# A change to a kernel

A Trainium2 kernel in Tile for eight cores. Each change is traced through the code before it is run; then its result is given, and at the end why.

## The inputs

From the reference program:

~~~python
D_MODEL = 1024
BATCH = 1
SEQ = 2048
DEPTH = 1
N_MIXERS = 4
MIXER_WIDTH = D_MODEL // 4
D_MIX = N_MIXERS * MIXER_WIDTH
SGU_HEADS = 4
SGU_CHUNK = 128
S5_GROUP = 16
S5_GROUPS = MIXER_WIDTH // S5_GROUP
S5_STATE = 64
S5_DT_MIN = 1e-3
S5_DT_MAX = 1e-1
LRU_HEADS = 4
LRU_CONV = 4
LRU_C = 8.0
FOX_HEADS = 4
FOX_HEAD_DIM = MIXER_WIDTH // FOX_HEADS
ATTN_BLOCK = 128
D_FF = 4 * D_MODEL
RMS_EPS = 1e-6
D_IN_PROJ = 8 * MIXER_WIDTH + FOX_HEADS
kernel_name = "hybrid_parallel_heads_sgu_s5_rglru_fox"
_first_inputs = setup_float32
_narrow_inputs = setup_float32
~~~

The reference program's inputs, by name, type and shape, before any split over the cores:

~~~text
x: bfloat16 [1, 2048, 1024]
norm1_g: bfloat16 [1, 1024]
w_in: bfloat16 [1, 1024, 2052]
sgu_norm_g: bfloat16 [1, 256]
sgu_w: bfloat16 [1, 4, 128, 128]
sgu_b: bfloat16 [1, 4, 128]
s5_lambda_re: bfloat16 [1, 16, 64]
s5_lambda_im: bfloat16 [1, 16, 64]
s5_log_dt: bfloat16 [1, 16]
s5_b_re: bfloat16 [1, 16, 64, 16]
s5_b_im: bfloat16 [1, 16, 64, 16]
s5_c_re: bfloat16 [1, 16, 16, 64]
s5_c_im: bfloat16 [1, 16, 16, 64]
s5_d: bfloat16 [1, 256]
s5_glu_w: bfloat16 [1, 256, 256]
s5_glu_b: bfloat16 [1, 256]
lru_conv_w: bfloat16 [1, 4, 256]
lru_conv_b: bfloat16 [1, 256]
lru_wa: bfloat16 [1, 4, 64, 64]
lru_ba: bfloat16 [1, 4, 64]
lru_wx: bfloat16 [1, 4, 64, 64]
lru_bx: bfloat16 [1, 4, 64]
lru_lambda: bfloat16 [1, 256]
fox_fgate_b: bfloat16 [1, 4]
mix_norm_g: bfloat16 [1, 1024]
w_out: bfloat16 [1, 1024, 1024]
norm2_g: bfloat16 [1, 1024]
w_mlp_in: bfloat16 [1, 1024, 4096]
w_mlp_out: bfloat16 [1, 4096, 1024]
final_g: bfloat16 [1024]
~~~

## The kernel

This version passes the check below. Parts that the changes do not touch are left out, as marked.

~~~python
import numpy as np
import ml_dtypes
import concourse.bass as bass
from concourse import mybir
from concourse.libnrt import PhysicalAddress, get_dma_mask_from_physical, logical_to_physical_core_id
BF = mybir.dt.bfloat16
F32 = mybir.dt.float32
AF = mybir.ActivationFunctionType
ALU = mybir.AluOpType
AX = mybir.AxisListType
EIGHT = ("core_a", "core_b", "hbm")
G8 = [list(range(8))]
EPS = 1e-6
NEG = -1.0e30
TWO_PI = 6.2831850
ONE2 = float(np.uint32(0x3F803F80).view(np.float32))
def input_shard_spec():
    return {
        "x": (None, EIGHT, None),
        "s5_lambda_re": (None, EIGHT, None),
        "s5_lambda_im": (None, EIGHT, None),
        "s5_log_dt": (None, EIGHT),
        "s5_b_re": (None, EIGHT, None, None),
        "s5_b_im": (None, EIGHT, None, None),
        "s5_c_re": (None, EIGHT, None, None),
        "s5_c_im": (None, EIGHT, None, None),
        "s5_d": (None, EIGHT),
    }
def _tables():
# ... lines 30 to 41 left out
    for r in range(8):
        a, b = (tri, full) if r // 4 == 0 else (zero, tri)
        masks[r] = np.concatenate([a, b, a.T, b.T], axis=1)
    grid = np.concatenate([np.arange(17), 16 * np.arange(128)]).astype(np.float32)
    grid = np.broadcast_to(grid, (128, 145)).copy()
    return ident, onehot, masks.astype(bf), grid
class Lazy:
    def __init__(self, make, parent=None):
        self.make, self.parent, self.real = make, parent, None
    def get(self):
        if self.real is None:
            self.real = self.make() if self.parent is None else self.make(self.parent.get())
        return self.real
    def __getitem__(self, key):
        return Lazy(lambda t: t[key], self)
    def __getattr__(self, name):
        if name not in ("rearrange", "unsqueeze", "broadcast_to", "bitcast"):
            raise AttributeError(name)
        return lambda *a, **k: Lazy(lambda t: getattr(t, name)(*a, **k), self)
    def root(self):
        return self if self.parent is None else self.parent.root()
def real(x):
    return x.get() if isinstance(x, Lazy) else x
class Pools:
    def __init__(self, pool, rotate):
        self.pool, self.rotate = pool, rotate
    def tile(self, shape, dt, **kw):
        def make():
            if kw.get("bufs", 1) == 2:
                return self.pool.tile(shape, dt, name=kw["name"], tag=self.rotate(kw["tag"]))
            return self.pool.tile(shape, dt, **kw)
        t = Lazy(make)
        t.tag, t.bufs = kw.get("tag"), kw.get("bufs", 1)
        return t
class Step:
    def __init__(self, eng, run, outs, ins, name, func=None):
        self.eng, self.run, self.outs, self.ins, self.name, self.func = eng, run, outs, ins, name, func
        self.result = None
class Steps:
    def __init__(self, warm):
        self.steps, self.warm = [], warm
    def add(self, eng, run, outs=(), ins=(), name="", func=None):
        self.steps.append(Step(eng, run, list(outs), list(ins), name, func))
        return self.steps[-1]
    def issue(self, order):
        before = None
        for i in order if order is not None else range(len(self.steps)):
            if i < 0:
                self.warm(i, i != before)
            else:
                st = self.steps[i]
                st.result = st.run()
            before = i
class Engine:
    def __init__(self, steps, eng, name):
        self._steps, self._eng, self._name = steps, eng, name
    def __getattr__(self, op):
        def call(*a, **k):
            def run():
                return getattr(self._eng, op)(*[real(x) for x in a], **{n: real(x) for n, x in k.items()})
            outs = [x for x in a[:1]] + [k[n] for n in ("accum_out",) if n in k]
            ins_ = [x for x in a[1:]] + [x for n, x in k.items() if n != "accum_out"]
            func = next((str(x) for x in a if isinstance(x, AF)), None)
            return self._steps.add(self._name, run, outs, ins_, op, func)
        return call
ORDER = [
# ... lines 108 to 137 left out
LAST = None
def kernel(tc, ins, outs):
    global LAST
    nc = tc.nc
    V, S, T, P, SY = nc.vector, nc.scalar, nc.tensor, nc.gpsimd, nc.sync
# ... lines 143 to 149 left out
    with es:
# ... lines 151 to 153 left out
        sb = mixs.enter_context(tc.sbuf_pool(name="mix", bufs=1))
# ... lines 155 to 160 left out
        def rotate(tag):
            turn[tag] = 1 - turn.get(tag, 1)
            return "%s%d" % (tag, turn[tag])
        def mm(shape, dt=F32, name="mm"):
            return psM.tile(shape, dt, name=name, tag=rotate("mm"))
        def sm(shape, dt=F32, name="sm"):
            return psS.tile(shape, dt, name=name, tag="sm")
        def st(shape, dt=F32, name="st"):
            return psA.tile(shape, dt, name=name, tag=rotate("st"))
        def pt_(shape, dt=F32, name="pt"):
            return psB.tile(shape, dt, name=name, tag=rotate("pt"))
        def po_(shape, dt=F32, name="po"):
            return psO.tile(shape, dt, name=name, tag="po")
        man = es.enter_context(tc.manual_schedule(engines={mybir.EngineType.PE, mybir.EngineType.DVE, mybir.EngineType.Activation, mybir.EngineType.SP}))
        chain = []
        def dep(later, earlier):
            tc.add_manual_dep(later.ins, earlier.ins.name,
                              mybir.DependencyInfo(mybir.DependencyClass.Sync, mybir.DependencyReason.DATA),
                              reason="pace")
        def paced(out, in_, depth=3, after=None):
            i = SY.dma_start(out, in_)
            if len(chain) >= depth:
                dep(i, chain[-depth])
            if after is not None:
                dep(i, after)
            chain.append(i)
            return i
        def flat(ap):
            return ap.flatten()
        xt = pers.tile([128, 2, 1024], BF, name="xt")
# ... lines 191 to 193 left out
        ident = pers.tile([128, 128], BF, name="ident")
        S.dma_start(ident[:], ident_d[:])
        grow = sb.tile([8, 128], BF, name="grow")
        S.dma_start(grow[:], flat(ins["norm1_g"][:]).rearrange("(r f) -> r f", f=128))
        lre = sb.tile([128, 1], BF, name="lre")
        lim = sb.tile([128, 1], BF, name="lim")
        ldt = sb.tile([128, 1], BF, name="ldt")
        grid = sb.tile([128, 145], F32, name="grid")
        w_in = ins["w_in"][0].rearrange("(k p) n -> p k n", p=128)
        win = winp.tile([128, 8, 2052], BF, name="win")
        for k4 in range(2):
            SY.dma_start(ldt[64 * k4:64 * k4 + 64, :], ins["s5_log_dt"][0:1, k4:k4 + 1].broadcast_to([64, 1]))
            lo, hi = ((1792, 2052), (1536, 1792))[k4]
            paced(win[:, :, lo:hi], w_in[:, :, lo:hi])
            if k4 == 0:
                SY.dma_start(lim[:], flat(ins["s5_lambda_im"][:]).unsqueeze(1))
                SY.dma_start(grid[:], grid_d[:])
        SY.dma_start(lre[:], flat(ins["s5_lambda_re"][:]).unsqueeze(1))
        bfb = sb.tile([128, 4], BF, name="bfb")
        lamc = sb.tile([128, 2], BF, name="lamc")
        braw = sb.tile([128, 2, 16], BF, name="braw")
        craw = sb.tile([32, 2, 2, 64], BF, name="craw")
        drow = sb.tile([32, 1], BF, name="drow")
        oneh = pers.tile([128, 24], F32, name="oneh")
# ... lines 218 to 228 left out
        ]
        for lo, hi in ((1280, 1536), (768, 1024), (512, 768), (1024, 1280), (0, 256), (256, 512)):
            paced(win[:, :, lo:hi], w_in[:, :, lo:hi])
            for _ in range(3):
                if small:
                    SY.dma_start(*small.pop(0))
        NV = 36
        vrow = sb.tile([NV, 128], BF, name="vrow")
# ... lines 237 to 242 left out
        masks = sb.tile([128, 512], BF, name="masks")
        SY.dma_start(masks[:], masks_d[bass.ds(pid, 1), :, :].rearrange("o p f -> (o p) f"))
        wg = sb.tile([128, 2, 2, 128], BF, name="wg")
        P.memset(wg[:], 0.0)
        for j, n in enumerate(("lru_wa", "lru_wx")):
            for hh in range(2):
                SY.dma_start(wg[64 * hh:64 * hh + 64, j, :, 64 * hh:64 * hh + 64],
                             ins[n][0].rearrange("(t e) i j -> e i t j", e=2)[hh])
        sgw = sb.tile([128, 4, 128], BF, name="sgw")
        SY.dma_start(sgw[:], ins["sgu_w"][0].rearrange("h t s -> t h s"))
        sgg = sb.tile([128, 256], BF, name="sgg")
        SY.dma_start(sgg[:], ins["sgu_norm_g"][0:1, :].broadcast_to([128, 256]))
        glw = sb.tile([128, 2, 256], BF, name="glw")
        SY.dma_start(glw[:], ins["s5_glu_w"][0].rearrange("(k p) n -> p k n", p=128))
        glb = sb.tile([1, 256], BF, name="glb")
        SY.dma_start(glb[:], ins["s5_glu_b"][0:1, :])
        onec = pers.tile([128, 1], F32, name="onec")
        V.memset(onec[:], 1.0)
        mhalf = pers.tile([128, 2], F32, name="mhalf")
        V.memset(mhalf[:], -0.5)
        onesb = pers.tile([128, 128], BF, name="onesb")
        V.memset(onesb[:], 1.0)
        triu = sb.tile([128, 128], BF, name="triu")
        P.affine_select(triu[:], onesb[:], [[1, 128]], ALU.is_ge, 0.0, base=0, channel_multiplier=-1)
        kaug = sb.tile([98, 8, 256], BF, name="kaug")
        qaug = sb.tile([98, 8, 128], BF, name="qaug")
        vaug = sb.tile([128, 8, 2, 80], BF, name="vaug")
        ust = sb.tile([128, 2052], BF, name="ust")
        mx = sb.tile([128, 8, 4], F32, name="mx")
        s5s = sb.tile([128, 2, 130], BF, name="s5s")
        P.memset(vaug[:, :, :, 64:65], 1.0)
        gt = sb.tile([128, 16, 32], BF, name="gt")
        ca = sb.tile([128, 2, 17, 32], BF, name="ca")
        wst = sb.tile([128, 2, 16, 32], BF, name="wst")
        bbb = sb.tile([128, 2, 32], BF, name="bbb")
# ... lines 278 to 283 left out
        def warm(kind, new):
            if new:
                wps[kind] = (po_, sm, mm, st, pt_)[-1 - kind]([128, 256], F32, "wps")
            w = real(wps[kind])
            T0.matmul(w[:], lhsT=onesb[:], rhs=onesb[:].unsqueeze(1).broadcast_to([128, 2, 128]), start=True, stop=True)
        steps = Steps(warm)
        LAST = steps
        T0, V0, S0, P0, sb0 = T, V, S, P, sb
        T, V, S, P = (Engine(steps, e, n) for e, n in ((T, "PE"), (V, "DVE"), (S, "ACT"), (P, "POOL")))
        sb = Pools(sb0, rotate)
        def lazy_ps(f, tag, bufs):
            def tile(shape, dt=F32, name=tag):
                t = Lazy(lambda: f(shape, dt, name))
                t.tag, t.bufs = "ps_" + tag, bufs
                return t
            return tile
        ps0 = (mm, sm, st, pt_, po_)
        mm, sm, st, pt_, po_ = (lazy_ps(f, n, c) for f, n, c in ((mm, "mm", 2), (sm, "sm", 1), (st, "st", 2), (pt_, "pt", 2), (po_, "po", 1)))
        def exchange(stream, outs_, sends):
            def run():
                o = [real(x) for x in outs_]
                with tc.collective(replica_groups=G8, shared_outs=o, sems=1, stream=stream) as cc:
                    inc = 0
                    for dst, src, kw in sends:
                        inc += cc.remote_dma_broadcast_einops(real(dst), real(src), remote_sem=cc.sems[0], **kw)
                    cc.wait_inc(cc.sems[0], inc, acquire=o)
            return steps.add("CC", run, list(outs_), [x for _, x, _ in sends], stream)
        junk = pers.tile([128, 1024], BF, name="junk")
        junk2 = sb.tile([128, 256], BF, name="junk2")
        hx = sb.tile([128, 2, 1024], BF, name="hx", tag="hx")
        def rstd(ssn, n, name):
            r = sb.tile([128, n], F32, name=name + "_r")
            V.tensor_scalar(r[:], ssn, EPS, None, ALU.add)
            P.tensor_tensor(r[:], r[:], mhalf[:, 0:n], ALU.pow)
            return r
        def f32copy(src, shape, name):
            t = sb.tile(shape, F32, name=name)
            V.tensor_copy(t[:], src)
            return t
        ss1 = sb.tile([128, 4], F32, name="ss1")
# ... lines 324 to 327 left out
        for b in range(2):
            r = sb.tile([128, 1], F32, name="n1%d_r" % b)
            V.scalar_tensor_tensor(r[:], ss1[:, 2 * b:2 * b + 1], EPS, ss1[:, 2 * b + 1:2 * b + 2], ALU.add, ALU.add)
            P.tensor_tensor(r[:], r[:], mhalf[:, 0:1], ALU.pow)
            r1.append(r)
        r1p = [s for s in steps.steps if s.eng == "POOL"][-1]
        def clear(tile):
            def run():
                i = P0.memset(tile[:], 0.0)
                tc.add_manual_dep(i.ins, r1p.result.ins.name,
                                  mybir.DependencyInfo(mybir.DependencyClass.NoSync, mybir.DependencyReason.DATA), reason="after norm1")
                return i
            steps.add("POOL", run, [tile[:]], [r1[1][:]], "memset")
# ... lines 341 to 343 left out
        dtt = sb.tile([128, 1], F32, name="dtt")
# ... lines 345 to 347 left out
        g1 = sb.tile([128, 8], F32, name="g1")
        V.tensor_copy(g1[:], pg1[:])
        thp = sb.tile([128, 1], F32, name="thp")
        V.tensor_scalar(thp[:], limf[:], dtt[:], 1.0 / (2.0 * np.pi), ALU.mult, ALU.mult)
        tph = sb.tile([128, 2, 145], F32, name="tph")
# ... lines 353 to 355 left out
        rnd = sb.tile([128, 2, 145], F32, name="rnd")
        MAGIC = 12582912.0
# ... lines 358 to 361 left out
        sc = sb.tile([128, 2, 145], F32, name="sc")
        S.activation(sc[:], tph[:], AF.Sin, scale=TWO_PI)
        hT = sb.tile([128, 8, 256], BF, name="hT")
        for b in range(2):
            for half in range(2):
                pt = (st if half == 0 else pt_)([128, 4, 128], BF, name="pt")
                for k in range(4):
                    kk = half * 4 + k
                    T.transpose(pt[:, k, :], hx[:, b, kk * 128:kk * 128 + 128], ident[:])
                if half == 0:
                    g = g1[:, half * 4:half * 4 + 4].unsqueeze(2).broadcast_to([128, 4, 128])
                    V.tensor_tensor(hT[:, half * 4:half * 4 + 4, b * 128:b * 128 + 128], pt[:], g, ALU.mult)
                else:
                    for k in range(4):
                        kk = half * 4 + k
                        S.mul(hT[:, kk, 128 * b:128 * b + 128], pt[:, k, :], g1[:, kk:kk + 1])
        lref = f32copy(lre[:], [128, 1], "lref")
        xdt = sb.tile([128, 1], F32, name="xdt")
        V.tensor_tensor(xdt[:], lref[:], dtt[:], ALU.mult)
        magt = sb.tile([128, 17], F32, name="magt")
        S.activation(magt[:], grid[:, 0:17], AF.Exp, scale=xdt[:])
        den = sb.tile([128, 1], F32, name="den")
# ... lines 384 to 388 left out
        fyl = sb.tile([128, 10], F32, name="fyl")
        V.tensor_copy(fyl[:, 8:10], lamc[:])
        fy = fyl[:, 0:8].rearrange("p (b h) -> p b h", b=2)
        src_k = sb.tile([64, 2, 4, 256], BF, name="src_k")
        src_q = sb.tile([64, 2, 4, 128], BF, name="src_q")
        src_v = sb.tile([128, 2, 4, 2, 64], BF, name="src_v")
        def proj(lo):
            pk = mm([128, 256], name="pk")
            for k in range(8):
                T.matmul(pk[:], lhsT=win[:, k, lo:lo + 128], rhs=hT[:, k, :], start=k == 0, stop=k == 7)
            return pk
        def do_k(t):
            pk = proj(1536 + 128 * t)
            for hh in range(2):
                half = pk[64 * hh:64 * hh + 64, :]
                if t == 0:
                    S.copy(src_k[:, :, hh, :], half.unsqueeze(1).broadcast_to([64, 2, 256]))
                else:
                    V.tensor_copy(src_k[:, 0, 2 + hh, :], half)
            if t == 1:
                V.tensor_copy(src_k[:, 1, 2:4, :], src_k[:, 0, 2:4, :])
        def do_v(b):
            pvv = mm([128, 260], name="pvv")
            for k in range(8):
                T.matmul(pvv[:], lhsT=hT[:, k, 128 * b:128 * b + 128], rhs=win[:, k, 1792:2052], start=k == 0, stop=k == 7)
            V.tensor_tensor(fy[:, b, :], pvv[:, 256:260], bfb[:], ALU.add)
            pv4 = pvv[:, 0:256].rearrange("p (h c) -> p h c", h=4)
            V.tensor_copy(src_v[:, 0, :, b, :], pv4)
            return pv4
        def do_q(t):
            pq = proj(1280 + 128 * t)
            for hh in range(2):
                src = pq[64 * hh:64 * hh + 64, :].rearrange("p (b f) -> p b f", b=2)
                if t == 1:
                    V.tensor_scalar(src_q[:, :, 2 * t + hh, :], src, 0.125, None, ALU.mult)
                else:
                    S.mul(src_q[:, :, 2 * t + hh, :], src, 0.125)
        pvA = do_v(0)
        pvB = do_v(1)
        fa = sb.tile([128, 10], F32, name="fa")
        V.scalar_tensor_tensor(fa[:], fyl[:], -1.0, fyl[:], ALU.mult, ALU.max)
        fm = sb.tile([128, 10], F32, name="fm")
        V.tensor_scalar(fm[:], fyl[:], -1.0, 0.0, ALU.mult, ALU.max)
        fe = sb.tile([128, 10], F32, name="fe")
        S.activation(fe[:], fa[:], AF.Exp, scale=-1.0)
        fl = sb.tile([128, 10], F32, name="fl")
# ... lines 435 to 439 left out
        ar = sb.tile([128, 17], F32, name="ar")
        ai = sb.tile([128, 17], F32, name="ai")
# ... lines 442 to 444 left out
        fspl = sb.tile([128, 10], F32, name="fspl")
        V.tensor_tensor(fspl[:], fm[:], fl[:], ALU.add)
        fp3 = sb.tile([128, 3, 8], BF, name="fp3")
        frem = sb.tile([128, 2, 8], F32, name="frem")
# ... lines 449 to 457 left out
        pcum = po_([128, 2, 8], name="pcum")
        for c, w in enumerate((triu, onesb)):
            for j in range(3):
                T.matmul(pcum[:, c, :], lhsT=w[:], rhs=fp3[:, j, :], start=j == 0, stop=j == 2)
        fcum = sb.tile([128, 16], F32, name="fcum")
        ftot = sb.tile([128, 4], F32, name="ftot")
# ... lines 464 to 466 left out
        fall = sb.tile([128, 8, 4], F32, name="fall")
# ... lines 468 to 470 left out
        nre = sb.tile([128, 1], F32, name="nre")
        V.tensor_scalar(nre[:], ar[:, 1:2], -1.0, None, ALU.add)
        fac = sb.tile([128, 4], F32, name="fac")
# ... lines 474 to 478 left out
        bb = sb.tile([128, 2, 16], F32, name="bb")
        btmp = sb.tile([128, 2, 16], F32, name="btmp")
# ... lines 481 to 484 left out
        def halves():
            for g in range(2):
                yield slice(64 * g, 64 * g + 64), slice(16 * g, 16 * g + 16)
        def cmul(dst, base, n, negate_im, E, tname):
            t = [sb.tile([128, 17, 16], F32, name="cm%d" % j, tag=tname[j]) for j in range(4)]
# ... lines 490 to 496 left out
            E.tensor_tensor(t[3][:, 0:n, :], aib, bre, ALU.mult)
            for pp, cs in halves():
                E.tensor_tensor(dst[pp, 0, 0:n, cs], t[0][pp, 0:n, :], t[1][pp, 0:n, :], ALU.subtract)
                if negate_im:
                    V.scalar_tensor_tensor(dst[pp, 1, 0:n, cs], t[2][pp, 0:n, :], -1.0, t[3][pp, 0:n, :], ALU.mult, ALU.subtract)
                else:
                    E.tensor_tensor(dst[pp, 1, 0:n, cs], t[2][pp, 0:n, :], t[3][pp, 0:n, :], ALU.add)
        cmul(wst, bb, 16, False, P, ("tau", "ix", "la", "ti"))
        cz = sb.tile([128, 2, 16], F32, name="cz")
        for pp, cs in halves():
            V.tensor_copy(cz[pp], pct[pp, :, cs])
        do_q(0)
        cmul(ca, cz, 17, True, V, ("ca0", "ca1", "ca2", "ca3"))
        fmask = sb.tile([128, 8, 4], F32, name="fmask")
        foff = sb.tile([128, 4], F32, name="foff")
        V.tensor_tensor(fmask[:], fall[:], oneh[:, 8:16].unsqueeze(2).broadcast_to([128, 8, 4]), ALU.mult)
        V.tensor_reduce(foff[:], fmask[:].rearrange("p r h -> p h r"), AX.X, ALU.add)
        ncc = sb.tile([128, 2, 4], F32, name="ncc")
        V.tensor_tensor(ncc[:], fcum[:, 0:8].rearrange("p (b h) -> p b h", b=2), foff[:].unsqueeze(1).broadcast_to([128, 2, 4]), ALU.add)
        c3 = sb.tile([128, 2, 2, 4, 3], BF, name="c3")
        rem1 = sb.tile([128, 2, 4], F32, name="rem1")
        rem2 = sb.tile([128, 2, 4], F32, name="rem2")
        def dup(t):
            return t[:].unsqueeze(2).broadcast_to([128, 2, 2, 4])
# ... lines 521 to 525 left out
        do_q(1)
        for pp, cs in halves():
            V.tensor_copy(bbb[pp, :, cs], bb[pp])
        cx = sb.tile([128, 2, 260], BF, name="cx")
        hsrc = sb.tile([128, 2, 4], BF, name="hsrc")
# ... lines 531 to 534 left out
        hall = sb.tile([128, 8, 2, 4], BF, name="hall")
# ... lines 536 to 538 left out
        src_c = sb.tile([24, 256], BF, name="src_c")
# ... lines 540 to 549 left out
        src_u = sb.tile([32, 8, 256], BF, name="src_u")
        for t in range(2):
            pu = proj(512 + 128 * t)
            for s_ in range(4):
                if t == 1:
                    V.tensor_copy(src_u[:, 4 * t + s_, :], pu[32 * s_:32 * s_ + 32, :])
                else:
                    S.copy(src_u[:, 4 * t + s_, :], pu[32 * s_:32 * s_ + 32, :])
        exchange("u", [ust[:]], [(ust[32 * q:32 * q + 32, q:q + 2048], src_u[:], dict(rearrange="R a S f -> S a (R f)")) for q in range(4)])
        pv = po_([128, NV], BF, name="pv")
        T.transpose(pv[:], vrow[:], ident[0:NV, 0:NV])
        vt = pers.tile([128, NV], F32, name="vt")
        V.tensor_copy(vt[:], pv[:])
        wT = sb.tile([128, 2, 4, 128], BF, name="wT")
        for c in range(2):
            pw = (sm if c == 0 else po_)([128, 4, 128], BF, name="pw")
            for m in range(4):
                T.transpose(pw[:, m, :], wst[:, c, 12 - 4 * m:16 - 4 * m, :].rearrange("p a b -> p (a b)"), ident[:])
            S.copy(wT[:, c], pw[:])
        drf = f32copy(drow[:], [32, 1], "drf")
        ddiag = sb.tile([32, 32], BF, name="ddiag")
# ... lines 571 to 575 left out
        gtm = sb.tile([32, 16, 32], BF, name="gtm")
# ... lines 577 to 579 left out
        rho = sb.tile([128, 128], F32, name="rho")
        V.tensor_copy(rho[:], magt[:, 16:17].broadcast_to([128, 128]))
        sp2 = sb.tile([128, 4], F32, name="sp2")
        V.tensor_scalar(sp2[:, 0:2], fspl[:, 8:10], 2.0, None, ALU.mult)
        V.tensor_scalar(sp2[:, 2:4], fspl[:, 8:10], -4.0, None, ALU.mult)
        hb = sb.tile([128, 4], F32, name="hb")
        V.tensor_scalar(hb[:], vt[:, BA:BA + 4], 0.5, None, ALU.mult)
        cdiag = sb.tile([128, 4, 2, 128], BF, name="cdiag")
# ... lines 588 to 591 left out
        src_o = sb.tile([128, 8, 64], BF, name="src_o")
        gate = []
        def s_chunk(i, c0):
            tot = (2 * i + 2) * 128
            cw = min(512, tot - c0)
            ps = st([128, 512], name="ps")
            last = c0 + cw == tot
            T.matmul(ps[:, 0:cw], lhsT=qaug[0:67, i, :], rhs=kf[0:67, c0:c0 + cw], start=True, stop=not last)
            if last:
                T.matmul(ps[:, cw - 256:cw], lhsT=ident[:], rhs=masks[:, 0:256], start=False, stop=True)
            gate.append(V.tensor_reduce(mx[:, i, c0 // 512:c0 // 512 + 1], ps[:, 0:cw], AX.X, ALU.max, negate=True))
        chunks = [(i, c0) for i in range(8) for c0 in range(0, (2 * i + 2) * 128, 512)]
        s_next = iter(chunks)
        def s_steps(n):
            for _ in range(n):
                s_chunk(*next(s_next))
        def attn_shift(i0, n):
            nm = sb.tile([128, n], F32, name="nm%d" % i0)
            V.tensor_reduce(nm[:], mx[:, i0:i0 + n, :], AX.X, ALU.min)
            mh = sb.tile([128, n, 2], BF, name="mh%d" % i0)
            V.tensor_copy(mh[:, :, 0], nm[:])
            V.tensor_tensor(mh[:, :, 1], nm[:], mh[:, :, 0], ALU.subtract)
            return mh
        def attn_shift2(i0, n, mh):
            pm = sm([2, n, 128], BF, name="pm")
            for j in range(n):
                T.transpose(pm[:, j, :], mh[:, j, :], ident[:])
            V.tensor_copy(qaug[96:98, i0:i0 + n, :], pm[:])
        pTs = {}
        def p_st(i, c0):
            nk = 2 * i + 2
            if c0 == 0:
                pTs[i] = sb.tile([128, 16, 128], BF, name="pT", tag="pT", bufs=2)
            cn = min(4, nk - c0)
            ps = pt_([128, 512], name="pst")
            for j in range(c0, c0 + cn):
                last = j >= nk - 2
                o = ps[:, (j - c0) * 128:(j - c0) * 128 + 128]
                T.matmul(o, lhsT=kf[0:98, j * 128:j * 128 + 128], rhs=qaug[0:98, i, :], start=True, stop=not last)
                if last:
                    mc = 256 + 128 * (j - nk + 2)
                    T.matmul(o, lhsT=ident[:], rhs=masks[:, mc:mc + 128], start=False, stop=True)
            S.activation(pTs[i][:, c0:c0 + cn, :], ps[:, 0:cn * 128].rearrange("p (j f) -> p j f", f=128), AF.Exp)
        def p_pv(po, g, i, c0):
            nk = 2 * i + 2
            for j in range(c0, min(c0 + 4, nk)):
                T.matmul(po[:, g, :], lhsT=pTs[i][:, j, :], rhs=vaug[:, j // 2, j % 2, 0:65], start=j == 0, stop=j == nk - 1)
        def attn_p(i0, n):
            po = po_([128, 4, 65], name="po")
            for g in range(n):
                for c0 in range(0, 2 * (i0 + g) + 2, 4):
                    p_st(i0 + g, c0)
                    p_pv(po, g, i0 + g, c0)
            rs = sb.tile([128, n], F32, name="rs%d" % i0)
            V.reciprocal(rs[:], po[:, 0:n, 64])
            V.tensor_tensor(src_o[:, i0:i0 + n, :], po[:, 0:n, 0:64], rs[:].unsqueeze(2).broadcast_to([128, n, 64]), ALU.mult)
        ynT = pers.tile([128, 8, 256], BF, name="ynT")
        gg = sb.tile([128, 2, 256], BF, name="gg")
        ga = sb.tile([128, 2, 512], BF, name="ga")
        def do_gate(t):
            pc = proj(1024 + 128 * t)
            S.activation(gg[:, t, :], pc[:], AF.Gelu_apprx_tanh)
        def do_a(b):
            pa = mm([128, 512], name="pa")
            for k in range(8):
                T.matmul(pa[:], lhsT=hT[:, k, 128 * b:128 * b + 128], rhs=win[:, k, 0:512], start=k == 0, stop=k == 7)
                if k in (3, 7):
                    s_steps(1)
            S.activation(ga[:, b, :], pa[:], AF.Gelu_apprx_tanh)
# ... lines 661 to 663 left out
        hm = sb.tile([128, 8, 8], F32, name="hm")
        ohp = oneh[:, 0:8].unsqueeze(2).broadcast_to([128, 8, 8])
        V.tensor_tensor(hm[:], hall[:].rearrange("p r t f -> p r (t f)"), ohp, ALU.mult)
        hsel = sb.tile([128, 8], F32, name="hsel")
        V.tensor_reduce(hsel[:], hm[:].rearrange("p r f -> p f r"), AX.X, ALU.add)
        V.tensor_copy(cx[:, :, 0:4], hsel[:].rearrange("p (t f) -> p t f", t=2))
        xc = sb.tile([128, 2, 256], BF, name="xc")
# ... lines 671 to 675 left out
        tr_ = sb.tile([128, 2, 256], F32, name="tr_", tag="L0")
        trs = sb.tile([128, 2], F32, name="trs")
        ti_ = sb.tile([128, 2, 256], F32, name="ti_", tag="ti")
        tau = sb.tile([128, 2, 256], F32, name="tau", tag="tau")
        la = sb.tile([128, 2, 256], F32, name="la", tag="la")
        lsum = sb.tile([128, 2, 2], F32, name="lsum")
# ... lines 682 to 689 left out
        vv = sb.tile([128, 2, 128], F32, name="vv", tag="ca3")
# ... lines 691 to 695 left out
        rt = sb.tile([128, 2, 128], F32, name="rt", tag="ca0")
        t5 = sb.tile([128, 2, 128], F32, name="t5", tag="ca1")
# ... lines 698 to 703 left out
        rs5 = sb.tile([128, 2, 128], F32, name="rs5", tag="ca2")
# ... lines 705 to 719 left out
        ysrc = sb.tile([128, 512], BF, name="ysrc")
        S.activation(ysrc[:], pY[:].rearrange("p i c -> p (i c)"), AF.Gelu_apprx_tanh)
        yrec = sb.tile([128, 2, 8, 32], BF, name="yrec")
# ... lines 723 to 727 left out
        sq = sb.tile([128, 2, 256], F32, name="sq", tag="sq")
# ... lines 729 to 731 left out
        trt = sb.tile([128, 2], F32, name="trt")
        V.scalar_tensor_tensor(trt[:], trs[:], 256.0, sp2[:, 2:4], ALU.add, ALU.mult)
        S.activation(lsum[:, 0, :], trt[:], AF.Exp)
        ix = sb.tile([128, 2, 256], F32, name="ix", tag="ix")
# ... lines 736 to 739 left out
        lh = sb.tile([128, 2, 256], F32, name="lh", tag="tau")
        lb = ti_
        def lru_b():
            P.tensor_tensor(ix[:], sq[:], ix[:], ALU.mult)
            V.scalar_tensor_tensor(lb[:], la[:], 1.0, ix[:], ALU.add, ALU.mult)
        def lru_scan():
            for t in range(2):
                V.tensor_tensor_scan(lh[:, t, :], la[:, t, :], lb[:, t, :], 0.0, ALU.mult, ALU.add)
                V.tensor_copy(lsum[:, 1, t:t + 1], lh[:, t, 255:256])
        lall = sb.tile([128, 8, 4], F32, name="lall")
        def lru_send():
            exchange("lru", [lall[:]], [
                (lall[:], lsum[:].rearrange("p a b -> p (a b)"), dict(repeat="R p f -> S p R f")),
            ])
        wo = pers.tile([128, 8, 1024], BF, name="wo")
        wm1 = [pers.tile([128, 8, 2048], BF, name="wm1a")]
        w1 = ins["w_mlp_in"][0].rearrange("(k p) n -> p k n", p=128)
        fgb = pers.tile([128, 1024], BF, name="fgb")
        wm1S = ExitStack()
        def load_wm1(half):
            for cg in range(8 * half, 8 * half + 8):
                lo = 256 * (cg % 8)
                for k4 in range(2):
                    paced(wm1[half][:, 4 * k4:4 * k4 + 4, lo:lo + 256], w1[:, 4 * k4:4 * k4 + 4, 256 * cg:256 * cg + 256], depth=2 + half)
        def load_a():
            w_out = ins["w_out"][0].rearrange("(k p) n -> p k n", p=128)
            for k2 in range(4):
                paced(wo[:, 2 * k2:2 * k2 + 2, :], w_out[:, 2 * k2:2 * k2 + 2, :], depth=2, after=gate[0].result if k2 == 0 else None)
            load_wm1(0)
        def load_b():
            winS.close()
            wm1p = wm1S.enter_context(tc.sbuf_pool(name="wm1p", bufs=1, side="right", reuse_waits="tile"))
            wm1.append(wm1p.tile([128, 8, 2048], BF, name="wm1b"))
            load_wm1(1)
            SY.dma_start(fgb[:], ins["final_g"][:].unsqueeze(0).broadcast_to([128, 1024]))
        steps.add("SP", load_a, [wo[:]], [mx[:, 0, 0:1]], "load_a")
        steps.add("SP", load_b, [win[:, :, :]], [wo[:]], "load_b")
# ... lines 777 to 785 left out
        sgT = sb.tile([128, 4, 128], BF, name="sgT")
        S.copy(sgT[:], psg[:])
        P.affine_select(sgT[:], sgT[:], [[0, 4], [1, 128]], ALU.is_ge, 0.0, base=0, channel_multiplier=-1)
        ssv = sb.tile([128, 2], F32, name="ssv")
# ... lines 790 to 793 left out
        vn = sb.tile([128, 4, 2, 64], BF, name="vn")
        ya = sb.tile([128, 2, 256], BF, name="ya")
        def sgu_v():
            for b in range(2):
                v_ = ga[:, b, 256:512]
                P.tensor_scalar(v_, v_, rv[:, b:b + 1], 0.0, ALU.mult, ALU.add)
                P.tensor_tensor(vn[:, :, b, :], v_.rearrange("p (h c) -> p h c", h=4), sgg[:].rearrange("p (h c) -> p h c", h=4), ALU.mult)
        def sgu_mix():
            px = mm([128, 4, 2, 64], name="px")
            for h in range(4):
                T.matmul(px[:, h], lhsT=sgT[:, h, :], rhs=vn[:, h, :, :], start=True, stop=True)
            for h in range(4):
                V.scalar_tensor_tensor(ya[:, :, 64 * h:64 * h + 64], px[:, h], vt[:, SGB + h:SGB + 1 + h], ga[:, :, 64 * h:64 * h + 64], ALU.add, ALU.mult)
        gst = {}
        def group_ss(y, name, amp=1.0):
            ss = sb.tile([128, 2], F32, name=name + "_ss")
            for b in range(2):
                S.activation(junk[:, 0:256], y[:, b, :], AF.Square, scale=amp / 16, accum_out=ss[:, b:b + 1])
            gst[name] = rstd(ss[:], 2, name)
        def group_out(y, cblk, name, amp=1.0, perm=False):
            r = gst[name]
            yb = sb.tile([128, 2, 256], BF, name=name + "_yb", tag="g_yb")
            for b in range(2):
                V.tensor_scalar(yb[:, b, :], y[:, b, :], r[:, b:b + 1], amp, ALU.mult, ALU.mult)
            pt = sm([128, 2, 2, 128], BF, name=name + "_pt")
            for b in range(2):
                for t in range(2):
                    T.transpose(pt[:, t, b, :], yb[:, b, 128 * t:128 * t + 128], ident[:])
            for t in range(2):
                g = vt[:, MG + cblk + t:MG + 1 + cblk + t]
                if perm:
                    S.mul(ynT[:, cblk + t, :].rearrange("p (a b i) -> p b a i", b=2, i=16), pt[:, t].rearrange("p b (a i) -> p b a i", i=16), g)
                else:
                    S.mul(ynT[:, cblk + t, :], pt[:, t].rearrange("p b f -> p (b f)"), g)
        lend = sb.tile([128, 2, 8], F32, name="lend")
        lpk = sb.tile([128, 2, 8], F32, name="lpk")
        hin = sb.tile([128, 2], F32, name="hin")
        yc = sb.tile([128, 2, 256], F32, name="yc", tag="L0")
        ycb = sb.tile([128, 2, 256], BF, name="ycb")
        s2 = sb.tile([128, 2, 256], BF, name="s2")
        ssc = sb.tile([128, 2], F32, name="ssc")
        rcb = sb.tile([128, 2, 2], BF, name="rcb")
        def lru_fin():
            for t in range(2):
                V.tensor_tensor_scan(lend[:, t, :], lall[:, :, t], lall[:, :, 2 + t], 0.0, ALU.mult, ALU.add)
            for t in range(2):
                V.scalar_tensor_tensor(lpk[:, t, :], lend[:, t, :], 1.0, oneh[:, 0:8], ALU.mult, ALU.mult, accum_out=hin[:, t:t + 1])
            for t in range(2):
                V.tensor_tensor_scan(yc[:, t, :], la[:, t, :], lb[:, t, :], hin[:, t:t + 1], ALU.mult, ALU.add)
            P.tensor_tensor(ycb[:], yc[:], gg[:], ALU.mult)
            S.activation(s2[:], ycb[:], AF.Square, scale=1.0 / 16)
        def lru_norm():
            pss = sm([128, 2], name="pss")
            for b in range(2):
                for t in range(2):
                    T.matmul(pss[:, b:b + 1], lhsT=s2[:, t, 128 * b:128 * b + 128], rhs=onesb[:, 0:1], start=t == 0, stop=t == 1)
            gst["rc"] = rstd(pss[:], 2, "rc")
        def lru_norm2():
            rc = gst["rc"]
            V.tensor_copy(rcb[:, 0, :], rc[:])
            V.tensor_tensor(rcb[:, 1, :], rc[:], rcb[:, 0, :], ALU.subtract)
            pR = sm([128, 256], name="pR")
            for b in range(2):
                for j in range(2):
                    T.matmul(pR[:, 128 * b:128 * b + 128], lhsT=rcb[:, j, b:b + 1].broadcast_to([128, 128]), rhs=ident[:], start=j == 0, stop=j == 1)
            for t in range(2):
                V.scalar_tensor_tensor(ynT[:, 4 + t, :], ycb[:, t, :], vt[:, MG + 4 + t:MG + 5 + t], pR[:], ALU.mult, ALU.mult)
        yrf = yrec[:].rearrange("p b r c -> p b (r c)")
        ybT = sb.tile([128, 2, 2, 128], BF, name="ybT")
        yg = sb.tile([128, 2, 256], F32, name="yg", tag="tau")
        tg = sb.tile([128, 2, 256], F32, name="tg", tag="ix")
        def glu1():
            pyt = sm([128, 2, 2, 128], BF, name="pyt")
            for b in range(2):
                for t in range(2):
                    T.transpose(pyt[:, b, t, :], yrf[:, b, 128 * t:128 * t + 128], ident[:])
            S.copy(ybT[:], pyt[:])
        def glu2():
            pgl = mm([128, 2, 256], name="pgl")
            for b in range(2):
                for t in range(2):
                    T.matmul(pgl[:, b, :], lhsT=ybT[:, b, t, :], rhs=glw[:, t, :], start=t == 0, stop=False)
                T.matmul(pgl[:, b, :], lhsT=onesb[0:1, :], rhs=glb[:], start=False, stop=True)
            S.activation(tg[:], pgl[:], AF.Tanh, scale=0.5)
        def glu3():
            P.tensor_scalar(tg[:], tg[:], 1.0, 1.0, ALU.add, ALU.mult)
            P.tensor_tensor(yg[:], tg[:], yrf, ALU.mult)
            group_ss(yg, "gb_", 0.5)
        sgu_v()
        sgu_mix()
        group_ss(ya, "ga_")
        attn_p(4, 2)
        lru_fin()
        lru_norm()
        glu1()
        lru_norm2()
        glu2()
        group_out(ya, 0, "ga_")
        glu3()
        attn_p(6, 2)
        yd = sb.tile([128, 2, 256], BF, name="yd")
        exchange("yd", [yd[:]], [
            (yd[:].rearrange("p b (h c) -> p (b h) c", h=4), src_o[:], dict(rearrange="R p S f -> S p R f")),
        ])
        group_out(yg, 2, "gb_", amp=0.5, perm=True)
        x2f = pers.tile([128, 2, 1024], F32, name="x2f")
        x2b = sb.tile([128, 2, 1024], BF, name="x2b", tag="hx")
        h2T = pers.tile([128, 8, 256], BF, name="h2T")
        pws = {}
        for b in range(2):
            for n in range(2):
                pw = (st if b == 0 else pt_)([128, 512], name="pwo")
                cs = slice(512 * n, 512 * n + 512)
                if n == 1:
                    T.matmul(pw[:], lhsT=ident[:], rhs=xt[:, b, cs], start=True, stop=False)
                for k in range(6):
                    T.matmul(pw[:], lhsT=ynT[:, k, 128 * b:128 * b + 128], rhs=wo[:, k, cs], start=n == 0 and k == 0, stop=False)
                pws[b, n] = pw
        ssd = sb.tile([128, 2], F32, name="ssd")
        S.activation(junk[:, 0:256], yd[:, 0, :], AF.Square, scale=1.0 / 16, accum_out=ssd[:, 0:1])
        V.scalar_tensor_tensor(junk2[:], yd[:, 1, :], 1.0 / 256, yd[:, 1, :], ALU.mult, ALU.mult, accum_out=ssd[:, 1:2])
        rd = rstd(ssd[:], 2, "rd")
        ydn = sb.tile([128, 2, 256], BF, name="ydn")
        for b in range(2):
            V.tensor_scalar(ydn[:, b, :], yd[:, b, :], rd[:, b:b + 1], None, ALU.mult)
        for b in range(2):
            pdt = (sm if b == 0 else mm)([128, 2, 128], BF, name="pdt")
            for t in range(2):
                T.transpose(pdt[:, t, :], ydn[:, b, 128 * t:128 * t + 128], ident[:])
            for t in range(2):
                g = vt[:, MG + 6 + t:MG + 7 + t]
                if b == 1:
                    V.tensor_scalar(ynT[:, 6 + t, 128 * b:128 * b + 128], pdt[:, t], g, None, ALU.mult)
                else:
                    S.mul(ynT[:, 6 + t, 128 * b:128 * b + 128], pdt[:, t], g)
        for b in range(2):
            for n in range(2):
                pw = pws[b, n]
                cs = slice(512 * n, 512 * n + 512)
                for k in range(6, 8):
                    T.matmul(pw[:], lhsT=ynT[:, k, 128 * b:128 * b + 128], rhs=wo[:, k, cs], start=False, stop=k == 7)
                if n == 0:
                    V.tensor_tensor(x2b[:, b, cs], pw[:], xt[:, b, cs], ALU.add)
                else:
                    S.copy(x2b[:, b, cs], pw[:])
        for b in range(2):
            for n in range(2):
                pt = (mm if n == 0 else po_)([128, 4, 128], BF, name="pt2")
                for k in range(4):
                    kk = n * 4 + k
                    T.transpose(pt[:, k, :], x2b[:, b, kk * 128:kk * 128 + 128], ident[:])
                if n == 0:
                    g = vt[:, N2:N2 + 4].unsqueeze(2).broadcast_to([128, 4, 128])
                    V.tensor_tensor(h2T[:, 0:4, b * 128:b * 128 + 128], pt[:], g, ALU.mult)
                else:
                    for k in range(4, 8):
                        S.mul(h2T[:, k, b * 128:b * 128 + 128], pt[:, k - 4, :], vt[:, N2 + k:N2 + k + 1])
        for b in range(2):
            for n in range(2):
                cs = slice(512 * n, 512 * n + 512)
                if n == 0:
                    V.tensor_tensor(x2f[:, b, cs], pws[b, n][:], xt[:, b, cs], ALU.add)
                else:
                    V.tensor_copy(x2f[:, b, cs], pws[b, n][:])
        phs = []
        for m in range(4):
            ph = (sm, mm, mm, po_)[m]([128, 256], name="ph")
            phs.append(ph)
        for k4 in range(2):
            for m in range(4):
                for k in range(4 * k4, 4 * k4 + 4):
                    T.matmul(phs[m][:], lhsT=wm1[0][:, k, 128 * m:128 * m + 128], rhs=h2T[:, k, :], start=k == 0, stop=k == 7)
        steps.issue(ORDER)
        T, V, S, P = T0, V0, S0, P0
        mm, sm, st, pt_, po_ = ps0
        mixs.close()
        late = es.enter_context(tc.sbuf_pool(name="late", bufs=1, reuse_waits="tile"))
        w2 = ins["w_mlp_out"][0].rearrange("(k p) n -> p k n", p=128)
        w2t = []
        for m in range(32):
            wt = late.tile([128, 1024], BF, name="wt%d" % m)
            w2t.append(wt)
        sb = late
        ss2 = sb.tile([128, 2], F32, name="ss2")
        rsq = sb.tile([128, 2], F32, name="rsq")
        hid = sb.tile([128, 32, 256], BF, name="hid")
        for m in range(32):
            paced(w2t[m][:], w2[:, m, :])
        for m in range(32):
            ph = real(phs[m]) if m < 4 else (st if m < 6 else pt_ if m < 8 else mm)([128, 256], name="ph")
            for k in range(8 if m >= 4 else 0):
                T.matmul(ph[:], lhsT=wm1[m // 16][:, k, 128 * (m % 16):128 * (m % 16) + 128], rhs=h2T[:, k, :], start=k == 0, stop=k == 7)
            rl = sb.tile([128, 256], BF, name="rl", bufs=6)
            S.activation(rl[:], ph[:], AF.Relu)
            V.tensor_tensor(hid[:, m, :], rl[:], rl[:], ALU.mult)
            if m in (8, 10):
                b = (m - 8) // 2
                S.activation(junk[:], x2f[:, b, :], AF.Square, scale=1.0 / 32, accum_out=ss2[:, b:b + 1])
            if m == 12:
                V.tensor_scalar(rsq[:], ss2[:], EPS, None, ALU.add)
                V.reciprocal(rsq[:], rsq[:])
        wm1S.close()
        gatp = es.enter_context(tc.sbuf_pool(name="gatp", bufs=1, side="right", reuse_waits="tile"))
        gats = [gatp.tile([128, 7, 1024], BF, name="gat%d" % b) for b in range(2)]
        out_v = outs[0][0].rearrange("(r b p) d -> b p r d", p=128, b=2)
        def to_first(arm):
            rank = arm.logical % 8
            phys = [logical_to_physical_core_id(arm.logical - rank + r, arm.node_id_4, trn_type="TRN2") for r in range(8)]
            first = PhysicalAddress.from_phys(phys[0], node_id=arm.node_id_4)
            ways = [get_dma_mask_from_physical(p, phys[0]) for p in phys]
            incs = sum(bin(w).count("1") for w in ways[1:])
            return rank, dict(pid=first.pnc, routing_id=first.rid, dma_engine_mask=ways[rank]), incs
        PO, SP_, DV = mybir.EngineType.Pool, mybir.EngineType.SP, mybir.EngineType.DVE
        osbs = [sb.tile([128, 1024], BF, name="osb%d" % b) for b in range(2)]
        x3gs = [sb.tile([128, 1024], BF, name="x3g%d" % b) for b in range(2)]
        r3s = [sb.tile([128, 1], F32, name="r3%d" % b) for b in range(2)]
        r3all = gatp.tile([128, 7, 1], F32, name="r3all")
        parts = [[(0, 512), (512, 1024)], [(0, 512), (512, 896), (896, 1024)]]
        with tc.collective(replica_groups=G8, shared_outs=[gats[0][:], gats[1][:], r3all[:]], sems=5, stream="out") as cc:
            for b in range(2):
                x3g, r3 = x3gs[b], r3s[b]
                ss3 = sb.tile([128, 3], F32, name="ss3%d" % b)
                last = len(parts[b]) - 1
                for n, (lo, hi) in enumerate(parts[b]):
                    cs = slice(lo, hi)
                    pm0 = st([128, 512], name="pm0")
                    for m in range(32):
                        T.matmul(pm0[:, 0:hi - lo], lhsT=hid[:, m, 128 * b:128 * b + 128], rhs=w2t[m][:, cs], start=m == 0, stop=m == 31)
                    x3 = sb.tile([128, 512], F32, name="x3", tag="x3", bufs=2)
                    V.scalar_tensor_tensor(x3[:, 0:hi - lo], pm0[:, 0:hi - lo], rsq[:, b:b + 1], x2f[:, b, cs], ALU.mult, ALU.add)
                    S.activation(junk[:, 0:hi - lo], x3[:, 0:hi - lo], AF.Square, scale=1.0 / 32, accum_out=ss3[:, n:n + 1])
                    if n == 0:
                        V.tensor_scalar(ss3[:, 0:1], ss3[:, 0:1], EPS, None, ALU.add)
                    elif n < last:
                        V.tensor_tensor(ss3[:, 0:1], ss3[:, 0:1], ss3[:, n:n + 1], ALU.add)
                    V.tensor_tensor(x3g[:, cs], x3[:, 0:hi - lo], fgb[:, cs], ALU.mult)
                    if b == 1:
                        for arm in tc.SwitchCoreId([PO]):
                            rank, way, _ = to_first(arm)
                            if rank > 0:
                                cc.remote_dma(gats[1][:, rank - 1, cs], x3g[:, cs], remote_sem=cc.sems[1 + n], **way)
                P.tensor_tensor(r3[:], ss3[:, 0:1], ss3[:, last:last + 1], ALU.add)
                P.tensor_tensor(r3[:], r3[:], mhalf[:, 0:1], ALU.pow)
                if b == 0:
                    V.tensor_scalar(osbs[0][:], x3g[:], r3[:], None, ALU.mult)
                    for arm in tc.SwitchCoreId([PO, SP_]):
                        rank, way, incs = to_first(arm)
                        if rank > 0:
                            cc.remote_dma(gats[0][:, rank - 1, :], osbs[0][:], remote_sem=cc.sems[0], **way)
                        else:
                            cc.wait_entry_barrier(synchronizes=[gats[0][:]])
                            SY.dma_start(out_v[0][:, 0, :], osbs[0][:])
                            cc.wait_inc(cc.sems[0], incs, acquire=[gats[0][:]])
                            SY.dma_start(out_v[0][:, 1:8, :], gats[0][:])
                else:
                    for arm in tc.SwitchCoreId([PO, SP_, DV]):
                        rank, way, incs = to_first(arm)
                        if rank > 0:
                            cc.remote_dma(r3all[:, rank - 1, :], r3[:], remote_sem=cc.sems[4], **way)
                        else:
                            V.tensor_scalar(osbs[1][:], x3g[:], r3[:], None, ALU.mult)
                            SY.dma_start(out_v[1][:, 0, :], osbs[1][:])
                            for n, (lo, hi) in enumerate(parts[1]):
                                cc.wait_inc(cc.sems[1 + n], incs, acquire=[gats[1][:, :, lo:hi]])
                            cc.wait_inc(cc.sems[4], incs, acquire=[r3all[:]])
                            for r in range(7):
                                V.tensor_scalar(gats[1][:, r, :], gats[1][:, r, :], r3all[:, r, :], None, ALU.mult)
                                SY.dma_start(out_v[1][:, 1 + r, :], gats[1][:, r, :])
~~~

## The check

Each version is built for the chip and then run in the instruction-level simulator with its race detector on. The run must end, and the outputs must be finite and agree with the reference within bounds. A version can fail by a data race, a semaphore race, a deadlock, NaN or inf, wrong values, a read of memory that it has not written, or a refusal by the build. The simulator fills memory that was never written with NaN and refuses most reads of bytes that still belong to an earlier tile. Tile gives a tile its slot at its first write; tiles of one tag take their slots in the order in which the code first writes them, while other ready work may be reordered; a deadlock over slots is found when the kernel is built. The race detector takes semaphore waits and drains, with what follows from them, as order. Queue order serves between TensorE's matmuls and transposes, except in the row-tile case below; on another engine it does not order a compute instruction's write after an earlier compute instruction's read, whatever the distance. It also counts as data races, when nothing orders them, two engines on one PSUM bank and 32-partition quadrant, reads included; two matmuls from different row tiles of one tiling mode into one bank and quadrant; and two Pool instructions in which different Q7 cores both read or both write the same 16 partitions, the cores being counted from each operand's start partition. A wait on an engine's compute instruction covers its earlier compute instructions. Most reads of SBUF or PSUM bytes last written under another tensor's name are refused, padding included.

## Change 1, to the kernel above

~~~diff
--- before.py
+++ after.py
@@ -1005,13 +1005,15 @@
             return rank, dict(pid=first.pnc, routing_id=first.rid, dma_engine_mask=ways[rank]), incs
         PO, SP_, DV = mybir.EngineType.Pool, mybir.EngineType.SP, mybir.EngineType.DVE
         osbs = [sb.tile([128, 1024], BF, name="osb%d" % b) for b in range(2)]
-        x3gs = [sb.tile([128, 1024], BF, name="x3g%d" % b) for b in range(2)]
-        r3s = [sb.tile([128, 1], F32, name="r3%d" % b) for b in range(2)]
-        r3all = gatp.tile([128, 7, 1], F32, name="r3all")
+        x3gs = [sb.tile([128, 1024], BF, name="x3g0"), sb.tile([128, 896], BF, name="x3g1")]
+        x3c = sb.tile([128, 1024 - 896 + 2], BF, name="x3c")
+        gatc = gatp.tile([128, 7, 1024 - 896 + 2], BF, name="gatc")
+        r30 = sb.tile([128, 1], F32, name="r30")
         parts = [[(0, 512), (512, 1024)], [(0, 512), (512, 896), (896, 1024)]]
-        with tc.collective(replica_groups=G8, shared_outs=[gats[0][:], gats[1][:], r3all[:]], sems=5, stream="out") as cc:
+        with tc.collective(replica_groups=G8, shared_outs=[gats[0][:], gats[1][:], gatc[:]], sems=3, stream="out") as cc:
             for b in range(2):
-                x3g, r3 = x3gs[b], r3s[b]
+                x3g = x3gs[b]
+                r3 = r30[:] if b == 0 else x3c[:, 1024 - 896:1024 - 896 + 2].bitcast(F32)
                 ss3 = sb.tile([128, 3], F32, name="ss3%d" % b)
                 last = len(parts[b]) - 1
                 for n, (lo, hi) in enumerate(parts[b]):
@@ -1026,16 +1028,17 @@
                         V.tensor_scalar(ss3[:, 0:1], ss3[:, 0:1], EPS, None, ALU.add)
                     elif n < last:
                         V.tensor_tensor(ss3[:, 0:1], ss3[:, 0:1], ss3[:, n:n + 1], ALU.add)
-                    V.tensor_tensor(x3g[:, cs], x3[:, 0:hi - lo], fgb[:, cs], ALU.mult)
-                    if b == 1:
+                    dst = x3c[:, 0:1024 - 896] if b == 1 and n == last else x3g[:, cs]
+                    V.tensor_tensor(dst, x3[:, 0:hi - lo], fgb[:, cs], ALU.mult)
+                    if b == 1 and n == last - 1:
                         for arm in tc.SwitchCoreId([PO]):
                             rank, way, _ = to_first(arm)
                             if rank > 0:
-                                cc.remote_dma(gats[1][:, rank - 1, cs], x3g[:, cs], remote_sem=cc.sems[1 + n], **way)
-                P.tensor_tensor(r3[:], ss3[:, 0:1], ss3[:, last:last + 1], ALU.add)
-                P.tensor_tensor(r3[:], r3[:], mhalf[:, 0:1], ALU.pow)
+                                cc.remote_dma(gats[1][:, rank - 1, 0:896], x3g[:], remote_sem=cc.sems[1], **way)
+                P.tensor_tensor(r3, ss3[:, 0:1], ss3[:, last:last + 1], ALU.add)
+                P.tensor_tensor(r3, r3, mhalf[:, 0:1], ALU.pow)
                 if b == 0:
-                    V.tensor_scalar(osbs[0][:], x3g[:], r3[:], None, ALU.mult)
+                    V.tensor_scalar(osbs[0][:], x3g[:], r3, None, ALU.mult)
                     for arm in tc.SwitchCoreId([PO, SP_]):
                         rank, way, incs = to_first(arm)
                         if rank > 0:
@@ -1049,13 +1052,15 @@
                     for arm in tc.SwitchCoreId([PO, SP_, DV]):
                         rank, way, incs = to_first(arm)
                         if rank > 0:
-                            cc.remote_dma(r3all[:, rank - 1, :], r3[:], remote_sem=cc.sems[4], **way)
+                            cc.remote_dma(gatc[:, rank - 1, :], x3c[:], remote_sem=cc.sems[2], **way)
                         else:
-                            V.tensor_scalar(osbs[1][:], x3g[:], r3[:], None, ALU.mult)
+                            V.tensor_scalar(osbs[1][:, 0:896], x3g[:], r3, None, ALU.mult)
+                            V.tensor_scalar(osbs[1][:, 896:1024], x3c[:, 0:1024 - 896], r3, None, ALU.mult)
                             SY.dma_start(out_v[1][:, 0, :], osbs[1][:])
-                            for n, (lo, hi) in enumerate(parts[1]):
-                                cc.wait_inc(cc.sems[1 + n], incs, acquire=[gats[1][:, :, lo:hi]])
-                            cc.wait_inc(cc.sems[4], incs, acquire=[r3all[:]])
+                            cc.wait_inc(cc.sems[1], incs, acquire=[gats[1][:, :, 0:896]])
+                            cc.wait_inc(cc.sems[2], incs, acquire=[gatc[:]])
                             for r in range(7):
-                                V.tensor_scalar(gats[1][:, r, :], gats[1][:, r, :], r3all[:, r, :], None, ALU.mult)
+                                f = gatc[:, r, 1024 - 896:1024 - 896 + 2].bitcast(F32)
+                                V.tensor_scalar(gats[1][:, r, 0:896], gats[1][:, r, 0:896], f, None, ALU.mult)
+                                V.tensor_scalar(gats[1][:, r, 896:1024], gatc[:, r, 0:1024 - 896], f, None, ALU.mult)
                                 SY.dma_start(out_v[1][:, 1 + r, :], gats[1][:, r, :])
~~~

### Trace

**Step 1. The hunks in order.**
- Hunk 1a: `x3gs[1]` shrinks to [128, 896] BF. New `x3c` is [128, 130] BF in `late`. New `gatc` is [128, 7, 130] BF in `gatp` and replaces `r3all`. `r30` replaces `r3s[0]`.
- Hunk 1b: `shared_outs` names `gatc[:]`, and `sems` goes from 5 to 3.
- Hunk 1c: `r3` is an access pattern. For b=1 it is `x3c[:, 128:130].bitcast(F32)`.
- Hunk 2: the last b=1 column block goes to `x3c[:, 0:128]`. One send of 896 columns on `sems[1]` replaces three sends. The two Pool operations take `r3` directly.
- Hunk 3: `x3c` is sent to `gatc` on `sems[2]`. Core 0 splits each scaling into 896 and 128 columns and waits twice instead of four times.

**Step 2. Space.** In `gatp`, the two `gats` take 2 x 7 x 1024 x 2 = 28672 bytes. `gatc` takes 7 x 130 x 2 = 1820, padded to 1824, so the total is 30496. The closed pool `wm1p` held 8 x 2048 x 2 = 32768 on the same side, so there is room. In `late`, `x3g1` loses 256 bytes, `x3c` adds 260 padded to 288, and one small statistic tile of 32 padded bytes disappears. The net growth is zero.

**Step 3. Alignment of the bitcasts.** `x3c[:, 128:130]` starts at byte 256 of its row. The row is 260 bytes, or 65 fp32 elements. `gatc[:, r, 128:130]` starts at 260r + 256: 256 at r=0, 1036 at r=3 and 1816 at r=6. All are multiples of 4. The gatc row is 1820 bytes, or 455 fp32 elements. Two bf16 elements become one fp32, giving [128, 1]. The Trainium skill requires an SBUF operand to start at a multiple of its element size, and these do. The last one ends at byte 1820, the tile's end.

**Step 4. Who writes x3g1 and x3c?** For b=1, `last` is 2.
- n=0: `dst = x3g[:, 0:512]`, with no send because `last - 1` is 1.
- n=1: `dst = x3g[:, 512:896]`. Columns 0 to 896 are now complete, and the send reads `x3g[:]`.
- n=2: `dst = x3c[:, 0:128]`, from `x3[:, 0:128]`, with `fgb[:, 896:1024]`. Shapes agree.

Then `P.tensor_tensor(r3, ss3[:, 0:1], ss3[:, last:last + 1], ALU.add)` writes bytes 256 to 260 of x3c, and the pow rewrites them. The send of `x3c[:]` reads 130 elements: 128 from VectorE and 2 from Pool. Both writers are recorded on the same tile, so the DMA depends on both. For b=0, all 1024 columns go to `x3gs[0]`, as before.

**Step 5. Does Pool race with VectorE on x3c?** VectorE writes bytes 0 to 256 and Pool writes 256 to 260. They are disjoint. The second Pool operation reads what the first wrote, core by core in the same partitions, so the cores do not cross. `ss3` is unchanged: EPS is added at n=0, n=1 is added into column 0, and column 2 joins in the Pool add.

**Step 6. Semaphores.** `incs` is the sum of mask bits for ranks 1 to 7, with one DMA per rank assumed for each semaphore. Formerly `sems[1]`, `[2]`, `[3]` and `[4]` each received one DMA per rank. Now `sems[0]` gets the b=0 send, `sems[1]` gets x3g1, and `sems[2]` gets x3c. Each is sent once per rank, so each reaches exactly `incs`. Indices 0 to 2 fit `sems=3`. No semaphore is shared between two sends of one rank, so no partial count can satisfy a wait.

**Step 7. The removed waits.** Four waits leave: those for columns 0 to 512, 512 to 896, 896 to 1024, and `r3all`. The first two are covered by `cc.wait_inc(cc.sems[1], incs, acquire=[gats[1][:, :, 0:896]])`. The other two are covered by `cc.wait_inc(cc.sems[2], incs, acquire=[gatc[:]])`. Every received byte that is read lies within an acquired region: `gats[1][:, r, 0:896]`, `gatc[:, r, 0:128]` and the factor `f`.

**Step 8. The unacquired strip gats[1][:, :, 896:1024].** No peer writes it now, since every send targets `0:896`. Core 0's VectorE writes it, under the name gats[1], before `SY.dma_start(out_v[1][:, 1 + r, :], gats[1][:, r, :])` reads the row. At r=0, 3 and 6 the row holds 896 + 128 written columns. Could that write meet an older reader of the bytes under `wm1b`? Those readers are hid matmuls. VectorE has since waited on pm0 matmuls that TensorE issued after them, and a wait covers earlier instructions of that engine. The strip is part of the declared `gats[1][:]`. A local write to a declared but unacquired part is unusual; the printed code shows no rule about it.

**Step 9. The entry handshake for gatc.** It is in `shared_outs`, exactly as `r3all` was, so a peer's send is held until the receiver has entered. Its bytes, 28672 to 30496, also lie in the region of the closed pool, as r3all's did.

**Step 10. Operands of the split scaling.** `V.tensor_scalar(gats[1][:, r, 896:1024], gatc[:, r, 0:128], f, None, ALU.mult)` has one bf16 tensor input and an fp32 [128, 1] scalar. All start at partition 0 in SBUF. The in-place operation on 896 columns overlaps its input exactly, as the full-row one did. For the own rows, `osbs[1][:, 0:896]` and `[896:1024]` together fill the tile before it is stored. The multiplied values and their rounding are those of the old code.

**Step 11. fp32 bits in a bf16 DMA.** Is the transport exact? Source and destination are both BF, so nothing is cast, and a copy keeps bits. The low halves of the 896 factors are arbitrary mantissa bits. About one in 256 has the bf16 exponent field all ones, so a few would read as bf16 NaN or inf. A check that judged DMA data as bf16 would object. Arithmetic only ever reads these bytes through the fp32 view, and outputs receive products alone. The Trainium skill does not say how a simulator judges copied bits, so this stays a risk and not a shown fault.

**Step 12. Switch arms.** The n=1 arm on Pool contains one send for ranks above 0 and nothing for rank 0, as each earlier arm did. The final arms use Pool, SP and VectorE, matching the engines of the new instructions. No other engine is added.

**Step 13. Weighing.** Counts, shapes, alignment, space and writers all close. The riskiest new access is the DMA of `x3c[:]` with an fp32 number viewed as bf16; equal dtypes on both ends and the fp32 view at `f = gatc[...].bitcast(F32)` close it as arithmetic. Behind it stands the local write into the unacquired strip, closed by the sends' `0:896`. If the version fails, a non-finite report on copied bits is the likeliest cause. The forecast is a pass.

Verdict before the run: it passes the check (chance of passing: 71 in 100).

### Result

The version produced NaN or inf.

~~~text
concourse.bass_interp.WorkerFailure: Worker process crashed during simulation: 4 (exit code 1)
Worker 4 raised bass_rust.NonfiniteError: x3c_1842 has 1 nan elements, 0.006009615384615385%
~~~

## Trying a fix

Step 11 found it. One NaN in 128 x 130 = 16640 elements is 0.006009615384615385%: a half of worker 4's fp32 `r3`, judged as BF when `x3c` is sent. Declaring `x3c` and `gatc` F32 keeps the joint send and makes every judged word finite.

~~~diff
--- before.py
+++ after.py
@@ -1007,6 +1007,6 @@
         osbs = [sb.tile([128, 1024], BF, name="osb%d" % b) for b in range(2)]
         x3gs = [sb.tile([128, 1024], BF, name="x3g0"), sb.tile([128, 896], BF, name="x3g1")]
-        x3c = sb.tile([128, 1024 - 896 + 2], BF, name="x3c")
-        gatc = gatp.tile([128, 7, 1024 - 896 + 2], BF, name="gatc")
+        x3c = sb.tile([128, 65], F32, name="x3c")
+        gatc = gatp.tile([128, 7, 65], F32, name="gatc")
         r30 = sb.tile([128, 1], F32, name="r30")
         parts = [[(0, 512), (512, 1024)], [(0, 512), (512, 896), (896, 1024)]]
@@ -1014,5 +1014,5 @@
             for b in range(2):
                 x3g = x3gs[b]
-                r3 = r30[:] if b == 0 else x3c[:, 1024 - 896:1024 - 896 + 2].bitcast(F32)
+                r3 = r30[:] if b == 0 else x3c[:, 64:65]
                 ss3 = sb.tile([128, 3], F32, name="ss3%d" % b)
                 last = len(parts[b]) - 1
@@ -1029,5 +1029,5 @@
                     elif n < last:
                         V.tensor_tensor(ss3[:, 0:1], ss3[:, 0:1], ss3[:, n:n + 1], ALU.add)
-                    dst = x3c[:, 0:1024 - 896] if b == 1 and n == last else x3g[:, cs]
+                    dst = x3c[:, 0:64].bitcast(BF) if b == 1 and n == last else x3g[:, cs]
                     V.tensor_tensor(dst, x3[:, 0:hi - lo], fgb[:, cs], ALU.mult)
                     if b == 1 and n == last - 1:
@@ -1056,11 +1056,11 @@
                         else:
                             V.tensor_scalar(osbs[1][:, 0:896], x3g[:], r3, None, ALU.mult)
-                            V.tensor_scalar(osbs[1][:, 896:1024], x3c[:, 0:1024 - 896], r3, None, ALU.mult)
+                            V.tensor_scalar(osbs[1][:, 896:1024], x3c[:, 0:64].bitcast(BF), r3, None, ALU.mult)
                             SY.dma_start(out_v[1][:, 0, :], osbs[1][:])
                             cc.wait_inc(cc.sems[1], incs, acquire=[gats[1][:, :, 0:896]])
                             cc.wait_inc(cc.sems[2], incs, acquire=[gatc[:]])
                             for r in range(7):
-                                f = gatc[:, r, 1024 - 896:1024 - 896 + 2].bitcast(F32)
+                                f = gatc[:, r, 64:65]
                                 V.tensor_scalar(gats[1][:, r, 0:896], gats[1][:, r, 0:896], f, None, ALU.mult)
-                                V.tensor_scalar(gats[1][:, r, 896:1024], gatc[:, r, 0:1024 - 896], f, None, ALU.mult)
+                                V.tensor_scalar(gats[1][:, r, 896:1024], gatc[:, r, 0:64].bitcast(BF), f, None, ALU.mult)
                                 SY.dma_start(out_v[1][:, 1 + r, :], gats[1][:, r, :])
~~~

Each sent word is now either `r3` itself or two finite bf16 values whose upper one supplies the fp32 exponent, so no word reads as NaN or inf. Rows stay 260 and 1820 bytes, and sends and counts are unchanged. The remaining risks are the narrowing bitcast from F32 to BF and the local write into the unacquired strip of `gats[1]`, which the first fault may have hidden. Both are moderate, so a pass is likely. Chance of passing: 83 in 100.

The patched version passed the check.

The run confirms that viewing the sent tile in F32 removes the report. It does not show which instruction raised it: "judged as BF when `x3c` is sent" is a reading, since the message names the tensor but no instruction. The bytes sent and the arithmetic are as before, so the patch quiets the check (not run on a chip). It gives up no part of the change. An fp32 view at the send alone was not tried.

## Why change 1 failed

Rule, from the message and the run: data that the simulator checks for NaN must be finite in the dtype in which it is viewed. Both versions of the tile have one dtype for declaration and send, so the runs do not separate the two. Before the change the factor had its own F32 tiles, `r3s` and `r3all`, and its own send; no bf16 view covered its bits.

On a chip only the checker objects: source and destination share a dtype, so by the skill's definition of a DMA cast nothing is converted, and the factor is used only through `.bitcast(F32)` (not run).

The trace in hindsight. Step 11 had the cause and let it go. It noted that "About one in 256 has the bf16 exponent field all ones" and then closed with "a risk and not a shown fault". The arithmetic it had begun weighs heavily. With 896 sent factors and arbitrary low bits, about 3.5 bad elements are expected, and the chance of none is (255/256)^896, about 3 percent. What stayed open was whether the simulator judges copied bits in the tile's dtype. The stated check fails a version by NaN or inf, and both the declaration of `x3c` and its whole-tile send showed those bits as BF, so a chance of 71 in 100 was too high.

Step 13 then let equal dtypes on both ends close it "as arithmetic". That shows the values survive, not that the check accepts the bits. The sizes, alignments, padding and semaphore counts of steps 2, 3 and 6 recount correctly. The unacquired strip of step 8 stands unchanged in the patched version and drew no report there.

To carry over. When a change lets a bf16 tile or view cover the bits of an fp32 value, count how many low halves would read as bf16 NaN or inf. Declaring the tile F32 and viewing the finite bf16 pairs inside it avoids the misreading.
